# A change to a kernel

A Trainium2 kernel in raw Bass. Each change is traced through the code before it is run; then its result is given, and at the end why.

## The inputs

From the reference program:

~~~python
D_MODEL = 1024
BATCH = 1
SEQ = 256
DEPTH = 2
DEC_BATCH = 8
DEC_SEQ = 8
PAST_LEN = 1024
PAGE_SIZE = 128
N_A = DEPTH // 2
N_B = DEPTH - N_A
HEAD_DIM = 64
H_A = D_MODEL // HEAD_DIM
H_B = D_MODEL // HEAD_DIM
D_FF = ((8 * D_MODEL // 3 + 255) // 256) * 256
LORA_W = 64
LORA_A = 64
LORA_V = 32
LORA_G = 128
ATTN_BLOCK = 128
RMS_EPS = 1e-6
LNX_EPS = 64e-5
kernel_name = 'rwkv7_fox_yoco_macaron_step'
~~~

The reference program's inputs, by name, type and shape:

~~~text
x_prompt: float32 [1, 256, 1024]
x_sample: float32 [8, 8, 1024]
cache_k: float32 [80, 128, 16, 64]
cache_v: float32 [80, 128, 16, 64]
cache_logf: float32 [80, 128, 16]
state_wkv: float32 [1, 8, 16, 64, 64]
state_shift: float32 [1, 8, 1024]
page_table: int32 [8, 8]
ffn_norm: float32 [2, 2, 1024]
ffn_w_in: float32 [2, 2, 1024, 5632]
ffn_w_out: float32 [2, 2, 2816, 1024]
mix_norm: float32 [2, 1024]
rw_mu: float32 [1, 6, 1024]
rw_w_rkv: float32 [1, 3, 1024, 1024]
rw_w0: float32 [1, 1024]
rw_w1: float32 [1, 1024, 64]
rw_w2: float32 [1, 64, 1024]
rw_a0: float32 [1, 1024]
rw_a1: float32 [1, 1024, 64]
rw_a2: float32 [1, 64, 1024]
rw_v0: float32 [0, 1024]
rw_v1: float32 [0, 1024, 32]
rw_v2: float32 [0, 32, 1024]
rw_g1: float32 [1, 1024, 128]
rw_g2: float32 [1, 128, 1024]
rw_k_k: float32 [1, 1024]
rw_k_a: float32 [1, 1024]
rw_r_k: float32 [1, 16, 64]
rw_lnx_w: float32 [1, 1024]
rw_lnx_b: float32 [1, 1024]
rw_w_o: float32 [1, 1024, 1024]
kv_norm: float32 [1024]
w_kv: float32 [1024, 2048]
k_norm: float32 [64]
w_f: float32 [1024, 16]
b_f: float32 [16]
fox_w_q: float32 [1, 1024, 1024]
fox_q_norm: float32 [1, 64]
fox_w_o: float32 [1, 1024, 1024]
~~~

## The kernel

This version passes the check below. Parts that the changes do not touch are left out, as marked.

~~~python
from contextlib import ExitStack
import numpy as np
import concourse.bass as bass
from concourse import mybir
P = 128
D = 1024
DT = D // P
TP, BS, TS = 256, 8, 64
T = TP + TS
QS = TS // BS
H, HD = 16, 64
HP = H // 2
FF = 2816
# ... lines 14 to 16 left out
C = 64
# ... lines 18 to 20 left out
SLOTS = 4
# ... lines 22 to 33 left out
    first, owner = {}, []
    def add(name, n, who="d"):
        first[name] = len(owner)
# ... lines 37 to 137 left out
def plan_slabs():
    slabs, first_slab, low_rank, count = [], {}, {}, [0] * SLOTS
# ... lines 140 to 169 left out
def const_arrays():
# ... lines 171 to 202 left out
    part, hd = i % C // H, i % H
# ... lines 204 to 219 left out
def build(nc, A, O):
    first, owner = plan_tiles()
# ... lines 222 to 225 left out
    freed = {"d": [0], "a": [0]}
# ... lines 227 to 235 left out
    slabs, first_slab, low_rank = plan_slabs()
    norms = ["ffn0", "mix0", "ffn1", "kv", "mix1", "ffn3"]
    split_norms = ["ffn0", "ffn1", "kv", "ffn2", "mix1", "ffn3"]
    with ExitStack() as ctx:
# ... lines 240 to 242 left out
        def S(name):
            if name not in sems:
                sems[name] = ctx.enter_context(nc.semaphore(name))
            return sems[name]
        TW = DT * T
# ... lines 248 to 259 left out
        root, rs = (x[:, 0:T] for x in s_pr)
        pt_sb = sb("pt_sb", [1, BS * PAGES], I32)
        ps = ctx.enter_context(nc.psum_tensor("ps", [P, 8, 512], F32))
# ... lines 263 to 273 left out
        def prm(name, m, row=0):
            r = row_of[name] + row * DT + m
            return par[:, r // P, r % P:r % P + 1]
# ... lines 277 to 302 left out
        xn_hi, xn_lo = feat(arena_r[:, o_xh:o_xh + TW]), feat(xn_r[:, :])
# ... lines 304 to 309 left out
        tile_done = S("tile_done")
        dve_freed = S("dve_freed_bank")
        act_freed = S("act_freed_bank")
        def bank(t, n=512, rows_=P):
            return ps[0:rows_, t % 8, 0:n]
        w_in = A["ffn_w_in"].rearrange("l s k m -> (l s) k m")
        w_out = A["ffn_w_out"].rearrange("l s k m -> (l s) k m")
        def cols(w, k0, k1, c0, n):
            return w[k0 * P:k1 * P, c0:c0 + n].rearrange("(k p) m -> p k m", p=P)
# ... lines 319 to 322 left out
        def slab(slot, k, n=256):
            return slot_(slot)[:, 0:k * n].rearrange("p (k m) -> p k m", k=k)
        def part(s, hi):
            slot, k, _ = slabs[s]
            return slot_(slot, True)[:, hi * SLAB:hi * SLAB + k * 256].rearrange("p (k m) -> p k m", k=k)
        def raw(s):
            return slab(slabs[s][0], slabs[s][1])
# ... lines 330 to 430 left out
        TURNED, OWN = slice(256, 384), slice(384, 384 + TS)
# ... lines 432 to 435 left out
        turn_at = {turned: n for n, turned in enumerate(turn_list)}
        def turn_bank(b, j, half):
            return PAGE_BANKS[(2 * turn_at[b, j] + half) % 4]
# ... lines 439 to 445 left out
        def _(sp):
            free_at = [None] * SLOTS
            def load(slot, pieces, frees):
                if free_at[slot]:
                    sp.wait_ge(*free_at[slot])
                for dst, src in pieces:
                    sp.dma_start(dst, src).then_inc(S(f"slab{slot}"), 16)
                free_at[slot] = frees
            def free_after(s, sem, value):
                free_at[slabs[s][0]] = (sem, value)
            def load_slab(s, src):
                load(slabs[s][0], [(raw(s), src)], None)
            def load_dense(name):
                for q in range(4):
                    s = first_slab[name] + q
                    load_slab(s, cols(dense[name], 0, DT, 256 * q, 256))
                    free_after(s, tile_done, tl(name, 2 * q + 1) + 1)
            def load_ffn(n, between=None):
# ... lines 464 to 472 stand in the diff
                        src = w[:, bass.ds(i * 512 + (j // 2 * 256 + j % 2 * FF), 256)]
                        slot = slabs[s0 + j][0]
                        sp.dma_start(slab(slot, DT), src.rearrange("(k p) m -> p k m", p=P)
                                     ).then_inc(S(f"slab{slot}"), 16)
                for j in range(4):
                    free_after(s0 + j, tile_done, base + 32 + 2 * j + 2)
                for j in range(2):
                    load_slab(s0 + 20 + j, cols(w, 0, DT, 2560 + j * FF, 256))
                    free_after(s0 + 20 + j, tile_done, base + 40 + 2 * j + 2)
                for mp in range(4):
                    for s3 in range(3):
                        s = first_slab[f"down{n}"] + 3 * mp + s3
                        k0, k1 = 8 * s3, min(8 * s3 + 8, FT)
                        load_slab(s, cols(w_out[n], k0, k1, 256 * mp, 256))
                        if s3 < 2:
                            free_after(s, S("down_slab_used"), 8 * n + 2 * mp + s3 + 1)
                        else:
                            free_after(s, tile_done, first[f"down{n}"] + 2 * mp + 2)
# ... lines 491 to 497 stand in the diff
                sp.dma_start(const[:, FIRST_CONST:], A["const"][:, FIRST_CONST:]).then_inc(S("consts_in"), 16)
                sp.dma_start(arena[0:BS, 6 * TW:6 * TW + D], A["state_shift"][0]).then_inc(S("shift_in"), 16)
                sp.dma_start(w_f, A["w_f"].rearrange("(k p) n -> p k n", p=P)).then_inc(S("wf_in"), 16)
                sp.dma_start(b_f[0:H, :], A["b_f"].rearrange("(h a) -> h a", a=1)).then_inc(S("wf_in"), 16)
                sp.dma_start(pt_sb[:, :], A["page_table"].rearrange("(a b) n -> a (b n)", a=1)).then_inc(S("pt_in"), 16)
            load_ffn(0, other_consts)
            load(LORA, [(wa1[:, :, 0:64], A["rw_w1"][0].rearrange("(k p) m -> p k m", p=P)),
                        (wa1[:, :, 64:128], A["rw_a1"][0].rearrange("(k p) m -> p k m", p=P)),
                        (wa2[0:HD, :], A["rw_w2"][0]), (wa2[HD:P, :], A["rw_a2"][0])],
                 (tile_done, first["wa2"] + 2 * DT))
            sp.dma_start(g1, A["rw_g1"][0].rearrange("(k p) m -> p k m", p=P)).then_inc(S("gate_in"), 16)
            sp.dma_start(g2, A["rw_g2"][0]).then_inc(S("gate_in"), 16)
            for name in "krv":
                load_dense(name)
            load_slab(first_slab["wo"], cols(dense["wo"], 0, DT, 0, 256))
            def store_states(p):
                sp.wait_ge(act_freed, freed["a"][first[f"SS{p}"] + 2])
                sp.dma_start(O["wkv_sample"][0, :, 2 * p:2 * p + 2, :, :].rearrange("b e i j -> (e i) b j"),
                             state_out[p % 3].rearrange("p (b j) -> p b j", b=BS)).then_inc(S(f"state_out{p % 3}"), 16)
            free_at[0] = (dve_freed, freed["d"][first[f"Y{CHUNKS - 1}"] + 2])
# ... lines 518 to 520 left out
            for q in range(1, 3):
                s = first_slab["wo"] + q
                load_slab(s, cols(dense["wo"], 0, DT, 256 * q, 256))
# ... lines 524 to 530 left out
            load_slab(s, cols(dense["wo"], 0, DT, 768, 256))
# ... lines 532 to 537 left out
            sp.wait_ge(S("pt_in"), 16)
            def page_of(b, j):
                G = b * PAGES + j
                return sp.value_load(pt_sb[0:1, G:G + 1], min_val=0, max_val=A["cache_k"].shape[0] - 1)
            def load_k(b, j):
                G = b * PAGES + j
                if G >= K_BUFFERS:
                    sp.wait_ge(S("page_turned"), G - K_BUFFERS + 1)
                sp.dma_start(k_page(b, j), A["cache_k"][bass.ds(page_of(b, j), 1)].rearrange("a t h d -> (a t) (h d)")
                             ).then_inc(k_page_in(b, j)[0], 16)
            def load_v(b, j):
                if b:
                    sp.wait_ge(S("v_page_free"), (b - 1) * PAGES + j + 1)
                sp.dma_start(v_page(j), A["cache_v"][bass.ds(page_of(b, j), 1)].rearrange("a t h d -> (a t) (h d)")
                             ).then_inc(S(f"v_page{j}"), 16)
            sp.wait_ge(tile_done, first["down2"] + DT)
            for j in range(PAGES - 1):
                load_v(0, j)
            for q in range(3):
                sp.wait_ge(tile_done, first["q"] + 2 * q + 2)
                for j in range(4 * q, 4 * q + 4):
                    load_k(j // PAGES, j % PAGES)
            sp.wait_ge(S("page_space"), 1)
# ... lines 561 to 583 left out
            for i in range(6):
                t, g, j = first["y"] + i, i % 3, i // 3
                sp.wait_ge(*((act_freed, freed["a"][t + 1]) if i % 2 else (dve_freed, freed["d"][t + 1])))
                dst = O["y_prompt"][0, g * P:(g + 1) * P] if g < 2 else O["y_sample"].rearrange("b t d -> (b t) d")
                sp.dma_start(dst[:, j * 512:(j + 1) * 512], y_tok[0:P if g < 2 else TS, g, j * 512:(j + 1) * 512]
                             ).then_inc(S("y_stored"), 16)
            sp.wait_ge(S("y_stored"), 96)
        @block.tensor
        def _(pe):
            def begin(t):
                if t >= 8:
                    who = owner[t - 8]
                    pe.wait_ge({"d": dve_freed, "a": act_freed}[who], freed[who][t - 7])
            def end(mm):
                mm.then_inc(tile_done, 1)
            def split(s):
                pe.wait_ge(S("w_lo"), s + 1)
            def mm3(out, s, k, mt, x_hi, x_lo, first_, last):
                cs = slice(mt * P, (mt + 1) * P)
                pe.matmul(out, part(s, 1)[:, k, cs], x_hi, start=first_, stop=False)
                pe.matmul(out, part(s, 1)[:, k, cs], x_lo, start=False, stop=False)
                return pe.matmul(out, part(s, 0)[:, k, cs], x_hi, start=False, stop=last)
            def dve_done(t):
                pe.wait_ge(dve_freed, freed["d"][t + 1])
            def act_done(t):
                pe.wait_ge(act_freed, freed["a"][t + 1])
            def norm(name):
                t = first["norm_" + name]
                begin(t)
                pe.wait_ge(S("squares"), norms.index(name) + 1)
                end(pe.matmul(bank(t, T), ones, root[:, :], start=True, stop=True))
            def gemm(name, x_hi, x_lo, ready=None, norm_name=None, parts=range(4)):
                for q in parts:
# ... lines 617 to 620 left out
                        (k, mt) for mt in range(2) for k in range(DT)]
                    for k, mt in order:
                        if k == 0:
                            begin(t + mt)
                        if ready and q == mt == 0:
                            if norm_name and k == DT - 1:
                                norm(norm_name)
                            pe.wait_ge(ready[0], ready[1] + k + 1)
                        mm = mm3(bank(t + mt, T), s, k, mt, x_hi[:, k, :], x_lo[:, k, :], k == 0, k == DT - 1)
                        if k == DT - 1:
# ... lines 631 to 641 stand in the diff
                        if stop and k == DT - 1 and j == mt == 0:
                            norm("ffn0")
                        mm = pe.matmul(ps[:, (base + mt) % 8, 0:T], part(j, s_hi)[:, k, mt * P:(mt + 1) * P], x[:, k, :],
                                       start=start and k == 0, stop=stop and k == DT - 1)
                        if stop and k == DT - 1:
# ... lines 647 to 656 stand in the diff
                one_pass(1, 1, low)
                pe.wait_ge(S("w_lo"), 2)
                one_pass(1, 0, high, stop=True)
            def ffn(n):
                name = f"ffn{n}"
                base, s0 = first[f"up{n}"], first_slab[f"up{n}"]
                d0 = freed["d"][base]
                xr = xn_ready(name)
                def up(j, k, mt):
                    mm = mm3(ps[:, (base + 2 * j + mt) % 8, 0:T], s0 + j % 4, k, mt, x_hi[name][:, k, :],
# ... lines 667 to 669 left out
                for j in range(4):
# ... lines 671 to 674 left out
                    split(s0 + j)
                    order = [(k, mt) for k in range(DT) for mt in range(2)] if j == 0 else [
                        (k, mt) for mt in range(2) for k in range(DT)]
                    for k, mt in order:
                        if k == 0:
                            begin(base + 2 * j + mt)
# ... lines 681 to 685 left out
                with pe.Fori(1, 5) as i:
                    for j in range(4):
                        pe.wait_ge(S("w_lo"), i * 4 + (s0 + j + 1))
                        order = [(k, mt) for k in range(DT) for mt in range(2)] if j == 0 else [
                            (k, mt) for mt in range(2) for k in range(DT)]
                        for k, mt in order:
                            if k == 0:
                                pe.wait_ge(dve_freed, i * 8 + (d0 + 2 * j + mt - 7))
                            up(j, k, mt)
                for j in (20, 21):
                    split(s0 + j)
                    for mt in range(2):
                        begin(base + 2 * j + mt)
# ... lines 699 to 701 left out
                for mp in range(4):
                    for s3 in range(3):
# ... lines 704 to 706 left out
                        for mt in range(2):
                            t = down + 2 * mp + mt
                            if s3 == 0:
                                begin(t)
                            for k in range(k0, k1):
                                if mp == mt == 0:
                                    pe.wait_ge(S("hid_split"), FT * n + k + 1)
                                mm = mm3(bank(t, T), s, k - k0, mt, hid_hi[:, k, :], hid_lo[:, k, :],
                                         k == 0, k == FT - 1)
                            if s3 == 2:
                                end(mm)
# ... lines 718 to 729 stand in the diff
                t = first["x"] + m
                end(pe.transpose(ps[:, t % 8, TP:T], xt[0:TS, 2, m * P:(m + 1) * P], ident[0:TS, 0:TS]))
            ffn(0)
            t = first["norm_mix0"]
            begin(t)
            pe.wait_ge(S("squares"), norms.index("mix0") + 1)
            for g, c0 in enumerate((0, P, T - P)):
                mm = pe.matmul(ps[:, t % 8, g:g + 1], root[:, c0:c0 + P], ones[:, 0:1], start=True, stop=True)
            end(mm)
# ... lines 739 to 741 left out
            begin(t)
# ... lines 743 to 747 left out
            begin(t)
# ... lines 749 to 755 left out
            begin(t)
            pe.wait_ge(S(f"slab{LORA}"), low_rank[1])
# ... lines 758 to 770 left out
            for m in range(DT):
                for e, pr in enumerate((slice(0, HD), slice(HD, P))):
                    t = first["wa2"] + 2 * m + e
                    begin(t)
# ... lines 775 to 777 left out
            for j in range(2):
                t = first["shift_out"] + j
                begin(t)
# ... lines 781 to 784 left out
            def head_sums(name, src, ready):
                for m in range(DT):
                    t = first[name] + m
                    begin(t)
                    pe.wait_ge(ready, m + 1)
                    end(pe.matmul(bank(t, T), pair, src[:, m, :], start=True, stop=True))
            def head_totals(name, src, ready, parts=1, ms=range(DT)):
# ... lines 792 to 794 left out
                for m in ms:
                    pe.wait_ge(ready, m + 1)
# ... lines 797 to 1145 left out
            def turn_space(b, j, half):
                n = turn_at[b, j]
                if n >= 2:
                    pe.wait_ge(S("turned_dve" if half else "turned_act"), n - 1)
# ... lines 1150 to 1161 left out
            def turn_probabilities(b):
                for half in range(2):
                    pe.wait_ge(S("p_row"), b * 3 + 2 * half + 1)
# ... lines 1165 to 1329 left out
        def _(act):
            def filled(t):
                act.wait_ge(tile_done, t + 1)
            def hi(s):
                slot, k, value = slabs[s]
                act.wait_ge(S(f"slab{slot}"), value)
                act.activation(part(s, 1), raw(s), ACT.Copy).then_inc(S("w_hi"), 1)
# ... lines 1337 to 1343 left out
            def high(name, m):
                act.activation(x_hi[name][:, m, :], h[:, m, :], ACT.Copy, scale=prm(*gain[name][:1], m, gain[name][1])
                               ).then_inc(S("xn_hi"), 1)
            def next_input(name, src, m):
                act.wait_ge(dve_freed, freed["d"][first[src] + m + 1])
# ... lines 1349 to 1351 left out
            def root_mean(name):
                t = first["norm_" + name]
                filled(t)
                act.activation(root[:, :], bank(t, T), ACT.Sqrt, bias=eps, scale=1.0 / D).then_inc(act_freed, 1)
            def gemm(name, norm_next=None):
                for q in range(4):
                    hi(first_slab[name] + q + 2)
# ... lines 1359 to 1361 left out
            def ffn(n):
                base, s0 = first[f"up{n}"], first_slab[f"up{n}"]
                d0 = freed["d"][base]
                def ups(i):
                    for j in range(4):
                        slot, _, value = slabs[s0 + j + 2]
                        act.wait_ge(S(f"slab{slot}"), i * 16 + value)
                        act.activation(part(s0 + j + 2, 1), raw(s0 + j + 2), ACT.Copy).then_inc(S("w_hi"), 1)
                        if i is peeled and j == 0 and n != 2:
                            root_mean(f"ffn{n}")
                        for mt in range(2):
                            if j % 2 == 0:
                                act.wait_ge(dve_freed, i * 8 + (d0 + 2 * j + mt + 1))
                                act.activation(sg[:, j + mt, :], sg[:, j + mt, :], ACT.Silu
                                               ).then_inc(S("silu_ready"), 1)
                            else:
                                act.wait_ge(dve_freed, i * 8 + (d0 + 2 * j + mt + 1))
                                f = 2 * (j // 2) + mt
                                act.activation(hid_hi[:, bass.ds(i * 4 + f, 1), :], hid[:, bass.ds(i * 4 + f, 1), :],
                                               ACT.Copy).then_inc(S("hid_hi"), 1)
# ... lines 1382 to 1385 left out
                for j in range(2):
                    hi(s0 + 22 + j)
                    for mt in range(2):
                        if j == 0:
                            act.wait_ge(dve_freed, d0 + 40 + mt + 1)
                            act.activation(sg[:, mt, :], sg[:, mt, :], ACT.Silu).then_inc(S("silu_ready"), 1)
                        else:
                            act.wait_ge(dve_freed, d0 + 42 + mt + 1)
                            act.activation(hid_hi[:, 20 + mt, :], hid[:, 20 + mt, :], ACT.Copy
                                           ).then_inc(S("hid_hi"), 1)
                for mp in range(4):
                    for s3 in range(3):
                        s = first_slab[f"down{n}"] + 3 * mp + s3 + 2
                        if s < len(slabs) and (n, mp, s3) != (0, 3, 2):
                            hi(s)
                    if n < 3:
                        for m in (2 * mp, 2 * mp + 1):
                            next_input(("mix0", "kv", "mix1")[n], f"down{n}", m)
                        if n == 0 and mp == 2:
# ... lines 1405 to 1416 stand in the diff
            t = first["norm_mix0"]
            filled(t)
            act.activation(rms_col, bank(t, 3), ACT.Sqrt, bias=eps, scale=1.0 / D).then_inc(act_freed, 1)
            hi(first_slab["k"] + 1)
            def high_inputs(name):
                for m in range(DT):
                    act.wait_ge(S("xs_raw"), mixes.index(name) * DT + m + 1)
                    act.activation(xs_hi[name][:, m, :], A_(mix_buf[name])[:, m, :], ACT.Copy).then_inc(S("xs_hi"), 1)
            high_inputs("k")
            filled(first["wa1"])
            act.activation(root[0:HD, :], bank(first["wa1"], T, HD), ACT.Tanh)
            act.activation(root[HD:P, :], ps[HD:P, first["wa1"] % 8, 0:T], ACT.Copy).then_inc(act_freed, 1)
            hi(first_slab["k"] + 2)
            for m in range(DT):
                for e, (out, bias) in enumerate(((A_(6), "rw_w0"), (A_(7), "rw_a0"))):
                    t = first["wa2"] + 2 * m + e
                    filled(t)
                    act.activation(out[:, m, :], bank(t, T), ACT.Sigmoid, bias=prm(bias, m)).then_inc(act_freed, 1)
            high_inputs("r")
            for q in range(3, 6):
                hi(first_slab["k"] + q)
            for m in range(DT):
                act.wait_ge(dve_freed, freed["d"][tl("k", m) + 1])
                act.activation(chunks(A_(10)[:, m, :]), Km[m], ACT.Square, scale=prm("rw_k_k", m)
                               ).then_inc(S("kk_sq"), 1)
            high_inputs("v")
            def r_out(q):
                for m in (2 * q, 2 * q + 1):
                    filled(tl("r", m))
                    act.activation(Rf[:, m, :], bank(tl("r", m), T), ACT.Copy).then_inc(act_freed, 1)
            hi(first_slab["r"] + 2)
            act.wait_ge(dve_freed, freed["d"][first["kk_norm"] + 1])
            act.activation(root[:, :], rs[:, :], ACT.Sqrt).then_inc(S("kk_root"), 1)
            act.wait_ge(S("shift_stored"), 32)
            r_out(0)
            hi(first_slab["r"] + 3)
            r_out(1)
            hi(first_slab["r"] + 4)
            r_out(2)
            r_out(3)
            hi(first_slab["r"] + 5)
            for m in range(DT):
                act.activation(Bm[m], chunks(A_(7)[:, m, :]), ACT.Identity, scale=prm("rw_k_a", m),
                               bias=omka[:, m:m + 1]).then_inc(S("k_scale"), 1)
            act.wait_ge(S("decay_sums"), 1)
            act.activation(A_(10), A_(9), ACT.Exp, scale=-DECAY).then_inc(S("decays"), 1)
            act.activation(A_(6), A_(6), ACT.Exp, scale=-DECAY).then_inc(S("decays"), 1)
            act.wait_ge(S("decays"), 2)
            act.activation(A_(9), A_(9), ACT.Exp, scale=DECAY).then_inc(S("decays"), 1)
            hi(first_slab["v"] + 2)
            hi(first_slab["v"] + 3)
# ... lines 1468 to 1504 left out
            def copy_removal_products(c):
# ... lines 1506 to 1510 left out
                for hf in range(2):
                    for e in range(2):
                        act.wait_ge(dve_freed, freed["d"][first[f"G{'ab'[hf]}{c}"] + e + 1])
# ... lines 1514 to 1517 left out
            def centred(c):
# ... lines 1519 to 1522 left out
                act.activation(chunk(Yf, c), yc, ACT.Copy).then_inc(act_freed, 1)
# ... lines 1524 to 1527 left out
            def affine(c, m0=0, m1=DT):
                act.wait_ge(S("y_scaled"), 4 * c + 4)
                for m in range(m0, m1):
                    act.activation(chunk(Yf, c)[:, m, :], chunk(Yf, c)[:, m, :], ACT.Identity,
                                   scale=prm("rw_lnx_w", m), bias=prm("rw_lnx_b", m)).then_inc(S("y_affine"), 1)
            def wo_high(c):
                act.wait_ge(S("wo_raw"), c + 1)
                act.activation(chunk(AR_(3), c), chunk(Yf, c), ACT.Copy).then_inc(S("wo_hi"), 1)
# ... lines 1536 to 1562 left out
            for m in range(DT):
                filled(first["g2"] + m)
                act.activation(gf[:, m, :], bank(first["g2"] + m, T), ACT.Copy).then_inc(act_freed, 1)
# ... lines 1566 to 1592 left out
            for p in range(HP):
                if p >= 3:
                    act.wait_ge(S(f"state_out{p % 3}"), 16 * (p // 3))
                for g in range(2):
                    t = first[f"SS{p}"] + g
                    filled(t)
                    act.activation(state_out[p % 3][:, g * 256:(g + 1) * 256], bank(t, 256), ACT.Copy).then_inc(act_freed, 1)
# ... lines 1600 to 1611 left out
            act.wait_ge(dve_freed, freed["d"][first["wo"] + DT])
            act.activation(wf_hi, w_f, ACT.Copy).then_inc(S("wf_hi"), 1)
            ffn(1)
            def head_roots(name, src_name, src, dst, sq_sem, norm_name, ahead=4, out=None):
                for q in range(4):
# ... lines 1617 to 1620 left out
                    for m in (2 * q, 2 * q + 1):
                        act.wait_ge(dve_freed, freed["d"][first[src_name] + m + 1])
# ... lines 1623 to 1625 left out
                act.activation(to, bank(first[name], to.shape[1]), ACT.Sqrt, bias=eps,
                               scale=1.0 / HD).then_inc(act_freed, 1)
# ... lines 1628 to 1634 left out
            for g, n in ((0, P), (1, P), (2, TS)):
                for j in range(2):
                    t = first["v_tok"] + 2 * g + j
                    filled(t)
                    act.activation(v_tok[0:n, g, j * 512:(j + 1) * 512], bank(t, 512, n), ACT.Copy).then_inc(act_freed, 1)
# ... lines 1640 to 1654 left out
            def probability_copy(b):
                act.wait_ge(S("p_turned"), b + 1)
                act.activation(p_T[:, 0:4, :], ps[:, turn_bank(b, PAGES, 0), :].rearrange("p (g c) -> p g c", g=4),
                               ACT.Copy).then_inc(S("turned_act"), 1)
            def fox_columns(hd):
                act.wait_ge(S("fox_turned"), hd + 1)
                act.activation(pT[:, hd % 2, :], ps[:, FOX, 0:3 * P], ACT.Copy).then_inc(S("fox_pT"), 1)
# ... lines 1662 to 1668 left out
            def out_high(m):
                act.wait_ge(S("fox_out"), m + 1)
                act.activation(oT_hi[:, m, 0:TP], oT[:, m, 0:TP], ACT.Copy).then_inc(S("o_hi"), 1)
            def past_forget(b, half):
# ... lines 1673 to 1676 left out
                elif not half:
                    act.wait_ge(dve_freed, freed["d"][first["q"] + DT])
# ... lines 1679 to 1724 left out
            act.activation(oT_hi[:, :, TP:T], oT[:, :, TP:T], ACT.Copy).then_inc(S("o_hi"), 1)
            gemm("fo", "ffn3")
            ffn(3)
            for i in (1, 3, 5):
# ... lines 1729 to 1731 left out
                act.activation(y_tok[0:n, g, j * 512:(j + 1) * 512], bank(t, 512, n), ACT.Copy).then_inc(act_freed, 1)
        @block.vector
        def _(dve):
# ... lines 1735 to 1739 left out
            def filled(t):
                dve.wait_ge(tile_done, t + 1)
            def free(ins, n=1):
                ins.then_inc(dve_freed, n)
            TT, TS_, STT, CP = dve.tensor_tensor, dve.tensor_scalar, dve.scalar_tensor_tensor, dve.tensor_copy
            def low(out, x, high):
                return TT(out, x, high.bitcast(F32), ALU.subtract)
            def lo(s):
                dve.wait_ge(S("w_hi"), s + 1)
                low(part(s, 0), raw(s), part(s, 1)).then_inc(S("w_lo"), 1)
            def inverse_root(name):
                t = first["norm_" + name]
                dve.wait_ge(act_freed, freed["a"][t + 1])
                link(dve.reciprocal(rs[:, :], root[:, :]))
            def low_input(name, m):
                dve.wait_ge(S("xn_hi"), split_norms.index(name) * DT + m + 1)
                STT(x_lo[name][:, m, :], h[:, m, :], prm(gain[name][0], m, gain[name][1]),
                    x_hi[name][:, m, :].bitcast(F32), ALU.mult, ALU.subtract).then_inc(S("xn_split"), 1)
# ... lines 1758 to 1773 left out
            def mixer_norm(param):
                dve.wait_ge(act_freed, freed["a"][first["norm_mix0"] + 1])
# ... lines 1776 to 1784 left out
                dve.sem_inc(dve_freed, 1)
            def ffn(n):
                base, s0 = first[f"up{n}"], first_slab[f"up{n}"]
                def ups(i):
                    for j in range(4):
                        dve.wait_ge(S("w_hi"), i * 4 + (s0 + j + 3))
                        low(part(s0 + j + 2, 0), raw(s0 + j + 2), part(s0 + j + 2, 1)).then_inc(S("w_lo"), 1)
                        if i is peeled and j == 0 and n != 2:
                            inverse_root(f"ffn{n}")
                        if j % 2 == 0:
                            for mt in range(2):
                                dve.wait_ge(tile_done, i * 8 + (base + 2 * j + mt + 1))
                                b_ = (base + 2 * j + mt) % 8
                                free(TT(sg[:, j + mt, :], ps[:, b_, 0:T], rs[:, :], ALU.mult))
                            continue
                        dve.wait_ge(S("silu_ready"), i * 4 + (n * FT + j + 1))
                        for mt in range(2):
                            f = 2 * (j // 2) + mt
                            TT(sg[:, f, :], sg[:, f, :], rs[:, :], ALU.mult).then_inc(S("gate_scaled"), 1)
# ... lines 1804 to 1810 left out
                        for mt in range(2):
                            f = 2 * (j // 2) + mt
                            dve.wait_ge(S("hid_hi"), i * 4 + (n * FT + f + 1))
                            low(hid_lo[:, bass.ds(i * 4 + f, 1), :], hid[:, bass.ds(i * 4 + f, 1), :],
# ... lines 1815 to 1819 left out
                lo(s0 + 22)
                for mt in range(2):
                    filled(base + 40 + mt)
                    free(TT(sg[:, mt, :], bank(base + 40 + mt, T), rs[:, :], ALU.mult))
                lo(s0 + 23)
                dve.wait_ge(S("silu_ready"), n * FT + FT)
                for mt in range(2):
                    TT(sg[:, mt, :], sg[:, mt, :], rs[:, :], ALU.mult).then_inc(S("gate_scaled"), 1)
# ... lines 1828 to 1831 left out
                for mt in range(2):
                    dve.wait_ge(S("hid_hi"), n * FT + 20 + mt + 1)
                    low(hid_lo[:, 20 + mt, :], hid[:, 20 + mt, :], hid_hi[:, 20 + mt, :]).then_inc(S("hid_split"), 1)
                following = ("mix0", "kv", "mix1", None)[n]
                for mp in range(4):
                    for s3 in range(3):
                        s = first_slab[f"down{n}"] + 3 * mp + s3 + 2
                        if s < len(slabs) and (mp, s3) != (3, 2):
                            lo(s)
                    for m in (2 * mp, 2 * mp + 1):
                        if m == DT - 2 and following in gain:
                            lo(first_slab[f"down{n}"] + 13)
                        filled(first[f"down{n}"] + m)
                        free(STT(h[:, m, :], bank(first[f"down{n}"] + m, T), 0.5, h[:, m, :], ALU.mult, ALU.add))
                        if following and 0 < m < DT - 1:
                            next_input(following, m - 1)
                if following in gain:
                    low_input(following, DT - 2)
                    low_input(following, DT - 1)
# ... lines 1851 to 1868 stand in the diff
            ffn(0)
            mixer_norm("mix_norm")
            xs_sample = xn[:, :, TP:T].rearrange("p m (b t) -> p m b t", b=BS)
            df = A_(0)
            df_s = df[:, :, TP:T].rearrange("p m (b t) -> p m b t", b=BS)
            for ms in (slice(0, 4), slice(4, DT)):
                TT(df[:, ms, 1:TP], xn[:, ms, 0:TP - 1], xn[:, ms, 1:TP], ALU.subtract)
                TS_(df[:, ms, 0:1], xn[:, ms, 0:1], -1.0, None, ALU.mult)
                TT(df_s[:, ms, :, 1:QS], xs_sample[:, ms, :, 0:QS - 1], xs_sample[:, ms, :, 1:QS], ALU.subtract)
                TT(df_s[:, ms, :, 0], shT[:, ms, :], xs_sample[:, ms, :, 0], ALU.subtract).then_inc(S("df_ready"), 1)
            def mixed(name, row, m, dst):
                return STT(dst[:, m, :], df[:, m, :], prm("rw_mu", m, mix_row[row]), xn[:, m, :], ALU.mult, ALU.add)
            def mixed_low(name, m):
                dve.wait_ge(S("xs_hi"), mixes.index(name) * DT + m + 1)
                x = mix_buf[name]
                low(AR_(x)[:, m, :], A_(x)[:, m, :], xs_hi[name][:, m, :]).then_inc(S("xs_split"), 1)
# ... lines 1885 to 1897 left out
            def head_rn(name, root_, rn):
                dve.wait_ge(act_freed, freed["a"][first[name] + 1])
                dve.reciprocal(rn, root_).then_inc(S("rn_ready"), 1)
            def copy_out(name, dst, ahead=4, between=(), norm_name=None):
                def banks(q):
                    for m in (2 * q, 2 * q + 1):
                        t = tl(name, m)
                        filled(t)
                        if norm_name:
                            free(TT(dst[:, m, :], bank(t, T), rs[:, :], ALU.mult))
                        else:
                            free(CP(dst[:, m, :], bank(t, T)))
                for q in range(4):
                    if name in first_slab and q < ahead:
                        lo(first_slab[name] + q + 2)
                    if norm_name and q == 0 and name != "vv":
                        inverse_root(norm_name)
                    if q < len(between):
                        between[q]()
# ... lines 1917 to 1957 left out
            dve.reciprocal(rs[:, :], root[:, :]).then_inc(S("rn_ready"), 1)
# ... lines 1959 to 1974 left out
            dve.wait_ge(dve_freed, freed["d"][first["kk_rep"] + DT])
# ... lines 1976 to 2000 left out
            dve.wait_ge(act_freed, freed["a"][tl("r", DT - 1) + 1])
# ... lines 2002 to 2041 left out
            def inverse_deviation(c):
                dve.wait_ge(act_freed, freed["a"][first[f"var{c}"] + 1])
                dve.reciprocal(rn_, rn_).then_inc(S("y_rn"), 1)
            def scaled(c):
# ... lines 2046 to 2050 left out
                dve.wait_ge(dve_freed, freed["d"][first[f"rep{c}"] + 4])
# ... lines 2052 to 2057 left out
            def wo_low(c):
                dve.wait_ge(S("wo_hi"), c + 1)
                low(chunk(AR_(9), c), chunk(Yf, c), chunk(AR_(3), c)).then_inc(S("wo_split"), 1)
# ... lines 2061 to 2066 left out
            def inverse(c):
# ... lines 2068 to 2070 left out
                for lv in lvs:
# ... lines 2072 to 2079 left out
                    dve.wait_ge(dve_freed, freed["d"][first[f"DDT{c}_{lv}"] + 2])
# ... lines 2081 to 2090 left out
                if c == 1:
                    dve.wait_ge(act_freed, freed["a"][first["g2"] + DT])
# ... lines 2093 to 2101 left out
            for c in range(CHUNKS):
# ... lines 2103 to 2118 left out
                if sample:
                    for hf in range(2):
# ... lines 2121 to 2123 left out
                        dve.wait_ge(act_freed, freed["a"][first[f"own_state{hf}"] + 2])
# ... lines 2125 to 2169 left out
            low(wf_lo, w_f, wf_hi).then_inc(S("wf_split"), 1)
# ... lines 2171 to 2176 left out
            def logf_start():
# ... lines 2178 to 2180 left out
                dve.wait_ge(dve_freed, freed["d"][t + 1])
# ... lines 2182 to 2225 left out
            dve.wait_ge(dve_freed, freed["d"][t + 1])
            dve.sem_inc(S("logf_tok_ready"), 1)
            ffn(2)
            def past_copies():
# ... lines 2230 to 2244 left out
                dve.wait_ge(dve_freed, freed["d"][t + 1])
# ... lines 2246 to 2282 left out
            dve.wait_ge(dve_freed, freed["d"][first["q_rep"] + DT])
# ... lines 2284 to 2301 left out
            def out_low(m):
                dve.wait_ge(S("o_hi"), m + 1)
                low(oT_lo[:, m, 0:TP], oT[:, m, 0:TP], oT_hi[:, m, 0:TP]).then_inc(S("o_split"), 1)
# ... lines 2305 to 2347 left out
            dve.wait_ge(dve_freed, freed["d"][first["q_rep"] + DT])
# ... lines 2349 to 2398 left out
            low(oT_lo[:, :, TP:T], oT[:, :, TP:T], oT_hi[:, :, TP:T]).then_inc(S("o_split"), 1)
# ... lines 2400 to 2402 left out
            dve.wait_ge(dve_freed, freed["d"][first["down3"] + DT])
# ... lines 2404 to 2409 left out
        def _(pool):
            pool.wait_ge(S("param_in"), 16)
            pool.wait_ge(S(f"slab{LORA}"), low_rank[1])
# ... lines 2413 to 2417 left out
            pool.wait_ge(dve_freed, freed["d"][first["shift_out"] + 2])
# ... lines 2419 to 2421 left out
            def state_in_(b):
                if b >= 2:
                    pool.wait_ge(tile_done, first[f"state_in{b // 2 - 1}"] + b % 2 + 1)
                pool.dma_start(state_in[b % 2][0:HD, :].rearrange("p (g j) -> p g j", g=H),
                               A["state_wkv"][0, b].rearrange("g i j -> i g j")).then_inc(S(f"state_in{b % 2}"), 16)
# ... lines 2427 to 2429 left out
            def joins(c, lvs):
                pool.wait_ge(S("LR1_ready"), c + 1)
                for lv in lvs:
                    k = join_count[c, lv]
                    if k >= 2:
                        before = next(x for x in join_count if join_count[x] == k - 2)
                        pool.wait_ge(tile_done, first[f"Z{before[0]}_{before[1]}"] + 2)
# ... lines 2437 to 2445 left out
            pool.wait_ge(dve_freed, freed["d"][first["wkv_prompt"] + 2])
# ... lines 2447 to 2453 left out
            pool.wait_ge(act_freed, freed["a"][first[f"tokK{CHUNKS - 1}"] + 1])
# ... lines 2455 to 2459 left out
            for name, src in (("v", v_tok), ("k", k_tok)):
                for g in range(3):
                    t = first[name + "_tok"] + 2 * g + 2
                    pool.wait_ge(*((dve_freed, freed["d"][t]) if name == "k" else (act_freed, freed["a"][t])))
# ... lines 2464 to 2498 left out
def kernel(**inputs):
# ... lines 2500 to 2502 left out
    arrays, A, O = {}, {}, {}
# ... lines 2504 to 2507 left out
    for name, a in given.items():
        arrays["in_" + name] = a
        A[name] = nc.dram_tensor("in_" + name, a.shape, mybir.dt.from_np(a.dtype), kind="ExternalInput").ap()
    for name, shape in _OUTS:
        O[name] = nc.dram_tensor("out_" + name, shape, F32, kind="ExternalOutput").ap()
# ... lines 2513 to 2515 left out
~~~

## The check

Each version is built for the chip and then run in the instruction-level simulator with its race detector on. The run must end, and the outputs must be finite and agree with the reference within bounds. A version can fail by a data race, a semaphore race, a deadlock, NaN or inf, wrong values, a read of memory that it has not written, or a refusal by the build. The simulator fills memory that was never written with NaN and refuses most reads of bytes that still belong to an earlier tile.

## Change 1, to the kernel above

~~~diff
--- before.py
+++ after.py
@@ -464,9 +464,13 @@
                 base, s0 = first[f"up{n}"], first_slab[f"up{n}"]
                 w = w_in[n]
                 for j in range(4):
-                    if j == 2 and between:
-                        between()
-                    load_slab(s0 + j, cols(w, 0, DT, j // 2 * 256 + j % 2 * FF, 256))
+                    if n == j == 0:
+                        sp.dma_start(raw(0)[:, 0:4], cols(w, 0, 4, 0, 256)).then_inc(S("first_half"), 16)
+                        load(slabs[0][0], [(raw(0)[:, 4:8], cols(w, 4, 8, 0, 256))], None)
+                    else:
+                        load_slab(s0 + j, cols(w, 0, DT, j // 2 * 256 + j % 2 * FF, 256))
+                if between:
+                    between()
                 with sp.Fori(1, 5) as i:
                     for j in range(4):
                         sp.wait_ge(tile_done, i * 8 + (base - 8 + 2 * j + 2))
@@ -491,7 +495,7 @@
             xt = arena[:, 3 * TW:3 * TW + 3 * D].rearrange("p (g d) -> p g d", g=3)
             sp.dma_start(const[:, 0:FIRST_CONST], A["const"][:, 0:FIRST_CONST]).then_inc(S("const_in"), 16)
             for g in range(2):
-                sp.dma_start(xt[:, g, :], A["x_prompt"][0, g * P:(g + 1) * P, :]).then_inc(S("x_in"), 16)
+                sp.dma_start(xt[:, g, :], A["x_prompt"][0, g * P:(g + 1) * P, :]).then_inc(S(f"x_in{g}"), 16)
             sp.dma_start(xt[0:TS, 2, :], A["x_sample"].rearrange("b t d -> (b t) d")).then_inc(S("xs_in"), 16)
             sp.dma_start(par_f[:, 0:rows], A["params"]).then_inc(S("param_in"), 16)
             def other_consts():
@@ -631,11 +635,13 @@
                             end(mm)
             def xn_ready(name):
                 return S("xn_split"), split_norms.index(name) * DT
-            def one_pass(j, s_hi, x, ready=None, start=False, stop=False):
+            def one_pass(j, s_hi, x, ready=None, start=False, stop=False, second=None):
                 base = first["up0"] + 2 * j
                 for k in range(DT):
                     if ready:
-                        pe.wait_ge(S(ready), k + 1)
+                        pe.wait_ge(S(ready), max(k + 1, 2 if start else 0))
+                    if k == 4 and second:
+                        pe.wait_ge(S(second), 1)
                     for mt in range(2):
                         if start and k == 0:
                             begin(base + mt)
@@ -647,10 +653,10 @@
                             end(mm)
             def first_slabs():
                 high, low = x_hi["ffn0"], x_lo["ffn0"]
-                pe.wait_ge(S("w_hi"), 1)
-                one_pass(0, 1, high, "xn_hi", start=True)
-                pe.wait_ge(S("w_lo"), 1)
-                one_pass(0, 0, high)
+                pe.wait_ge(S("first_hi"), 1)
+                one_pass(0, 1, high, "xn_hi", start=True, second="w_hi")
+                pe.wait_ge(S("first_lo"), 1)
+                one_pass(0, 0, high, second="w_lo")
                 pe.wait_ge(S("w_hi"), 2)
                 one_pass(1, 1, high, start=True)
                 one_pass(0, 1, low, "xn_split", stop=True)
@@ -718,12 +724,16 @@
                         if s3 < 2:
                             mm.then_inc(S("down_slab_used"), 1)
             xt = arena[:, 3 * TW:3 * TW + 3 * D].rearrange("p (g d) -> p g d", g=3)
+            pe.wait_ge(S("warm_ready"), 1)
+            for _ in range(10):
+                pe.matmul(ps[:, 0, 0:P], rs[:, 0:P], rs[:, 0:P], start=True, stop=True)
             pe.wait_ge(S("const_in"), 16)
-            pe.wait_ge(S("x_in"), 32)
-            for m in range(DT):
-                t = first["x"] + m
-                begin(t)
-                for g in range(2):
+            for g in range(2):
+                pe.wait_ge(S(f"x_in{g}"), 16)
+                for m in range(DT):
+                    t = first["x"] + m
+                    if g == 0:
+                        begin(t)
                     pe.transpose(ps[:, t % 8, g * P:(g + 1) * P], xt[:, g, m * P:(m + 1) * P], ident)
             pe.wait_ge(S("xs_in"), 16)
             for m in range(DT):
@@ -1405,12 +1415,22 @@
                             act.activation(fstat[:, 0, 0:1], eps, ACT.Sqrt)
             act.wait_ge(S("eps_ready"), 2)
             act.activation(fstat[:, 0, 0:1], eps, ACT.Sqrt)
-            hi(0)
+            def first_high(m):
+                filled(first["x"] + m)
+                act.activation(xn_hi[:, m, :], bank(first["x"] + m, T), ACT.Copy, scale=prm("ffn_norm", m)
+                               ).then_inc(S("xn_hi"), 1)
             act.wait_ge(S("param_in"), 16)
-            for m in range(DT):
-                act.wait_ge(dve_freed, freed["d"][first["x"] + m + 1])
-                high("ffn0", m)
+            first_high(0)
+            first_high(1)
+            act.wait_ge(S("first_half"), 16)
+            act.activation(part(0, 1)[:, 0:4], raw(0)[:, 0:4], ACT.Copy).then_inc(S("first_hi"), 1)
+            first_high(2)
+            act.wait_ge(S(f"slab{slabs[0][0]}"), 16)
+            act.activation(part(0, 1)[:, 4:8], raw(0)[:, 4:8], ACT.Copy).then_inc(S("w_hi"), 1)
+            for m in range(3, DT):
+                first_high(m)
             hi(1)
+            act.wait_ge(dve_freed, freed["d"][first["x"] + DT])
             for m in range(DT):
                 square("ffn0", m)
             ffn(0)
@@ -1851,18 +1871,22 @@
                 if following:
                     add_square(following, DT - 2)
                     add_square(following, DT - 1)
+            dve.memset(rs[:, 0:P], 1.0).then_inc(S("warm_ready"), 1)
             dve.memset(eps, RMS_EPS).then_inc(S("eps_ready"), 1)
             dve.memset(eps_ln, LNX_EPS).then_inc(S("eps_ready"), 1)
             for m in range(DT):
                 filled(first["x"] + m)
                 free(CP(h[:, m, :], bank(first["x"] + m, T)))
+            for half, (ready, done) in enumerate((("first_hi", "first_lo"), ("w_hi", "w_lo"))):
+                k = slice(4 * half, 4 * half + 4)
+                dve.wait_ge(S(ready), 1)
+                low(part(0, 0)[:, k], raw(0)[:, k], part(0, 1)[:, k]).then_inc(S(done), 1)
+            dve.wait_ge(dve_freed, freed["d"][first["x"] + DT])
+            for m in range(DT):
+                low_input("ffn0", m)
             dve.wait_ge(S("param_in"), 16)
             link(TS_(omka, par[:, row_of["rw_k_a"] // P, row_of["rw_k_a"] % P:row_of["rw_k_a"] % P + DT],
                      -1.0, 1.0, ALU.mult, ALU.add))
-            dve.wait_ge(dve_freed, freed["d"][first["x"] + DT])
-            lo(0)
-            for m in range(DT):
-                low_input("ffn0", m)
             for m in range(DT):
                 add_square("ffn0", m)
             lo(1)
~~~

### Trace

1. Hunks, in order.
- `load_ffn`: slab 0 of FFN 0 loads as two DMAs, on `first_half` and `slab{slot}`. `between()` moves behind the four loads.
- `x_in` (count 32) becomes `x_in0` and `x_in1` (16 each).
- `one_pass`: a floor of 2 on the `ready` wait when `start`, and an extra `second` wait at k=4.
- `first_slabs`: waits on `first_hi`/`first_lo`, then `w_hi`/`w_lo` at k=4.
- PE opening: ten matmuls of `rs[:, 0:P]` into bank 0 after `warm_ready`. Transposes run with g outermost.
- ACT: `first_high` reads the PSUM bank of tile `x`+m, not `h`. Slab 0's high part is made in halves, and a `dve_freed` wait precedes the squares.
- DVE: memset of `rs[:, 0:P]`, slab 0's low part in halves, the low inputs moved ahead of `param_in` and `omka`.

2. Slab 0 DMAs. `n == j == 0` holds only at n=0, j=0. The destinations `raw(0)[:, 0:4]` and `[:, 4:8]` are [128,4,256], and `cols(w, 0, 4, 0, 256)` and `cols(w, 4, 8, 0, 256)` have that same shape. They cover rows 0..511 and 512..1023. The slab semaphore still gets one 16 from this slab, so every later slab value is unchanged. The other 16 goes to `first_half` alone. The Trainium skill's DMA page warns that two in-flight DMAs on one semaphore can fill each other's count; the separate names avoid that.

3. Does moving `between` block SP? With `SLOTS = 4`, the first four loads meet `free_at` of None, so nothing waits ahead of `other_consts`. The next wait on SP is in the Fori, after `between()`. Constants arrive later but do not depend on an FFN tile. The only printed caller with a `between` is `load_ffn(0, other_consts)`.

4. Input transposes. `x_in0` reaches 16 before any `xt[:, 0, ...]` read, and `x_in1` before any g=1 read. For m=0, 3 and 7 the g passes write columns 0..127 and 128..255 of each bank; the later sample pass writes 256..319 and alone calls `end`. So `filled(x+m)` still implies all three pieces in PE program order, in which the PSUM page says matmuls complete. `begin(t)` runs once per tile.

5. Warm-up matmuls. Who writes `rs` first? `dve.memset(rs[:, 0:P], 1.0)` fills exactly the 128 columns read, and `warm_ready` orders it. The output is 128 fp32 columns, 512 bytes in one bank. Its values of 128 do not matter if tile `x`+0 uses bank 0: the transposes overwrite columns 0..127. PE owns both writes. No bank reader has started, since every reader needs `tile_done`. The operands are the family used in `matmul(bank(t, T), ones, root[:, :], ...)`; the exact declaration is left out.

6. Could `rs` be rewritten under those matmuls? `inverse_root` waits for ACT's root, which waits for a norm tile issued on PE after the warm-up. The memset shares the DVE with `reciprocal` and is separated from it by that chain. No overlap.

7. High inputs. `param_in` is awaited before `prm("ffn_norm", m)`. `filled(first["x"] + m)` orders the bank read after the last transpose. An fp32 PSUM source and a high-part SBUF destination are legal for ScalarE. The `x_hi["ffn0"]` alias and `gain` entry are left out; the surrounding names fit `xn_hi` and row 0. The value is still x times gain, because `h` was a plain copy of the bank.

8. Is the bank overwritten while ACT still reads it? Tile ownership releases it through `dve_freed` only, so `begin` no longer suffices. With x tiles at 0..7 and up0 at 8, the first writes hit banks 0 and 1. At k=0, `max(k + 1, 2 if start else 0)` gives 2, so ACT has finished both. By k=7 the first pass has waited for `xn_hi` of 8. The start of slab 1 in banks 2 and 3 therefore follows all ACT reads, as do later tiles. The exact plan is left out, but the floor matches this layout.

9. DVE copy against ACT read of one bank. `free(CP(h[:, m, :], bank(...)))` and `first_high(m)` both wait only for `filled(x+m)`. For m=0, 3 and 7 nothing orders the two reads. The PSUM page says ScalarE-read with VectorE-read on one bank and quadrant raises a collision on silicon. That is a genuine hazard for hardware. As a memory race, both accesses are reads and no bytes change. Whether the detector counts two reads as a bank conflict is not shown. This stays open as the main risk.

10. First-slab halves on ACT. `first_high(0)` and `(1)`, then `first_half` of 16, then the first copy increments `first_hi`. After `first_high(2)`, the slab wait of 16 admits the second copy, which increments `w_hi` to 1. Then m=3..7 follow and `hi(1)` makes 2. `xn_hi` totals 8 as before.

11. Low halves on DVE. Half 0 waits `first_hi` and writes `part(0, 0)[:, 0:4]` over the raw bytes in place; ACT's read of that half is complete. Half 1 waits `w_hi` of 1 and covers 4..7, incrementing `w_lo` once. `lo(1)` later gives 2, so all global counts hold.

12. PE consumption. The high pass for k=0..3 has `first_hi`; k=4..7 has `w_hi`. The low pass has `first_lo` and `w_lo` at the same boundary. No k reads an unwritten half. Accumulation starts only at k=0 of the first pass and stops in the later `xn_split` pass.

13. Moved DVE reads. `low_input` reads `par` before DVE's own `param_in` wait, but each waits for `xn_hi`, which ACT increments after its `param_in` wait. `h` is covered by the retained `dve_freed` wait for tile `x`+7. `omka` still follows `param_in`. ACT's squares read `h` after the added wait for x+DT.

14. Deadlock walk: DVE memset, PE warm-up and transposes, then ACT first highs and DVE copies. DVE low inputs need ACT highs 3..7, which need no DVE result. PE's `xn_split` wait follows. No cycle.

15. The riskiest access is ACT's read of the x banks: reuse by PE is closed by the floor of 2, while the read beside DVE's copy is unordered but changes nothing. The forecast is that the version should pass, with a bank conflict as the leading alternative.

Verdict before the run: it passes the check (chance of passing: 68 in 100).

### Result

The version failed with a data race.

~~~text
PsumBankConflict: PSUM bank conflict (core 0): Activation READ(ps) and the earlier DVE READ(ps) both use PSUM bank 0, partitions 0-31, and nothing orders them: the earlier instruction is DVE instruction #4 and engine Activation is only synchronized with DVE instructions through #3.
Prior Instruction I-15537 : DVE TensorCopy wait:S[tile_done]>=1 out=[dt.float32@h_set:[[2560, 128], [1, 320]]] in=[dt.float32@ps_set:[[4096, 128], [1, 320]]]  update:S[dve_freed_bank]++1
Current Instruction I-13629 : ACT Activation wait:S[tile_done]>=1 out=[dt.float32r@arena_r_set+19712:[[28160, 128], [1, 320]]] in=[dt.float32@ps_set:[[4096, 128], [1, 320]], 0, dt.float32@par_set:[[256, 128], [1, 1]], 0] func=ActivationFunctionType.Copy  update:S[xn_hi]++1
~~~

## Trying a fix

Step 9 found this fault: DVE's copy and ACT's `first_high` wait only for `S[tile_done]>=1` and both read bank 0, like the other seven. Each pair needs an order; putting DVE second lets `dve_freed` cover ACT's read too.

~~~diff
--- before.py
+++ after.py
@@ -1877,4 +1877,5 @@
             for m in range(DT):
                 filled(first["x"] + m)
+                dve.wait_ge(S("xn_hi"), m + 1)
                 free(CP(h[:, m, :], bank(first["x"] + m, T)))
             for half, (ready, done) in enumerate((("first_hi", "first_lo"), ("w_hi", "w_lo"))):
~~~

All eight pairs gain an order, and `begin` now covers ACT's reads whichever banks `up0` takes, even if `norm_ffn0` puts it at tile 9, where the floor of 2 would miss bank 2. ACT's eight highs wait for PE and DMAs only, so no cycle appears, and the later `dve_freed` wait follows them. A second fault hidden behind the first, in the split slab or the warm-up, remains the main risk. Chance of passing: 86 in 100.

The patched version passed the check.

The run confirms the new order of the eight pairs; the patched version was not run on a chip. The patch cures the fault. It gives up overlap: copy m now follows highs 0 to m, so copies 3 to 7 also follow the second slab load, and `first_lo`, behind the last copy, follows all eight highs. Making ACT wait for `dve_freed` instead would need a new floor. "PE and DMAs only" is false: ACT also awaits `eps_ready`, which DVE's opening memsets raise. Where `up0` starts is set by `plan_tiles`, whose body is left out.

## Why change 1 failed

The rule is in the Trainium skill's PSUM page, and the message bears it out: two engines may not access one bank and quadrant at once, reads included. ACT's wait for `eps_ready` reaches only the three opening memsets. Before the change, each high waited for its `dve_freed` count and read `h` in SBUF. On a chip the page reports `PSUM_COLLISION`, status 1004 and mostly wrong data for colliding reads.

The trace in hindsight. Step 9 went wrong. It found the exact pair, cited the page's collision rule, then set it aside: "both accesses are reads and no bytes change". That carried an SBUF notion of a race into PSUM. It was true that the detector's treatment of two reads was "not shown", but the page had already made the pair a fault on the chip, so it should have weighed towards a failure.

Step 15 repeated the error with "unordered but changes nothing". The page says colliding readers mostly get wrong data, so `xn_hi` or `h` can be wrong.

Step 8 examined only PE's reuse of the banks, and its layout is doubtful. `one_pass` calls `norm("ffn0")` before the first `up0` tile ends, so `up0` likely starts at tile 9, in banks 1 and 2. A floor of 2 would then leave ACT's third read open. Step 15's "closed by the floor of 2" rests on the same layout. In the patched version `dve_freed` covers that read wherever `up0` starts.

Step 14 says that ACT's highs "need no DVE result", which overlooks ACT's earlier wait for `eps_ready`. The memsets that raise it come before DVE's copies, so there is still no cycle.

To carry over. When a change moves an engine's source from an SBUF copy to the PSUM bank it was copied from, look for a wait between that read and the copying engine's read: two reads of one bank and quadrant by different engines also conflict when nothing orders them.
